# A change to a kernel

A Trainium2 kernel in raw Bass. Each change is traced through the code before it is run; then its result is given, and at the end why.

## The inputs

From the reference program:

~~~python
D_MODEL = 1024
BATCH = 1
SEQ = 1024
DEPTH = 1
DEC_BATCH = 8
DEC_SEQ = 4
PAST_LEN = 2048
PAGE_SIZE = 128
GLA_HEADS = 4
GLA_DK = D_MODEL // 8
GLA_DV = D_MODEL // 4
GLA_RANK = 16
GLA_TAU = 16.0
GLA_CHUNK = 64
DIL_GROUPS = ((128, 1), (512, 4), (2048, 16))
N_DIL = 3
DIL_HEADS = 4
DIL_HD = D_MODEL // 8
MEM_LEN = 256
MEM_HEADS = 4
MEM_HD = D_MODEL // 8
ROPE_THETA = 10000.0
PEER_HEADS = 8
PEER_NKEYS = 128
PEER_N = PEER_NKEYS * PEER_NKEYS
PEER_DKEY = D_MODEL // 4
PEER_TOPK = 16
PEER_BLOCK = 128
N_BRANCH = 3
EPS = 1e-6
NEG = -1e30
IN_SIZES = (GLA_HEADS * GLA_DK, GLA_HEADS * GLA_DK, GLA_HEADS * GLA_DV, GLA_HEADS * GLA_DV,
            GLA_RANK, N_DIL * 3 * DIL_HEADS * DIL_HD, MEM_HEADS * MEM_HD, N_BRANCH * D_MODEL)
W_IN_COLS = sum(IN_SIZES)
kernel_name = "hybrid_gla_dilated_peer_step"
_drawn_inputs = setup_inputs
def setup_inputs(seed: int = 0) -> dict:
    key = jax.random.key(seed)
    ks = iter(jax.random.split(key, 64))
    f32 = jnp.float32
    def nrm(shape, scale=1.0):
        return jax.random.normal(next(ks), shape, f32) * scale
    def gain(dim):
        return 1.0 + 0.02 * jax.random.normal(next(ks), (dim,), f32)
    d = D_MODEL
    inp = {}
    inp["x_prompt"] = nrm((BATCH, SEQ, d))
    inp["x_sample"] = nrm((DEC_BATCH, DEC_SEQ, d))
    inp["mem_prompt"] = nrm((BATCH, MEM_LEN, d))
    inp["state_gla"] = nrm((DEC_BATCH, GLA_HEADS, GLA_DK, GLA_DV))
    for gi, (wd, r) in enumerate(DIL_GROUPS):
        wb = min(wd, PAST_LEN)
        inp["cache_dil_k%d" % gi] = nrm((DEC_BATCH, wb, DIL_HEADS, DIL_HD))
        inp["cache_dil_v%d" % gi] = nrm((DEC_BATCH, wb, DIL_HEADS, DIL_HD))
    inp["cache_mem_k"] = nrm((DEC_BATCH, MEM_LEN, MEM_HEADS, MEM_HD))
    inp["cache_mem_v"] = nrm((DEC_BATCH, MEM_LEN, MEM_HEADS, MEM_HD))
    inp["ln1_g"] = gain(d)
    inp["w_in"] = nrm((d, W_IN_COLS), d ** -0.5)
    inp["gla_wg2"] = nrm((GLA_RANK, GLA_HEADS * GLA_DK), GLA_RANK ** -0.5)
    inp["gla_bg"] = nrm((GLA_HEADS * GLA_DK,), 0.1)
    inp["gla_onorm_g"] = gain(GLA_DV)
    inp["dil_qn_g"] = gain(DIL_HD)
    inp["dil_kn_g"] = gain(DIL_HD)
    inp["mem_norm_g"] = gain(d)
    inp["w_mem_kv"] = nrm((d, 2 * MEM_HEADS * MEM_HD), d ** -0.5)
    inp["mem_qn_g"] = gain(MEM_HD)
    inp["mem_kn_g"] = gain(MEM_HD)
    inp["w_br_gla"] = nrm((GLA_HEADS * GLA_DV, d), (GLA_HEADS * GLA_DV) ** -0.5)
    inp["w_br_dil"] = nrm((DIL_HEADS * DIL_HD, d), (DIL_HEADS * DIL_HD) ** -0.5)
    inp["w_br_mem"] = nrm((MEM_HEADS * MEM_HD, d), (MEM_HEADS * MEM_HD) ** -0.5)
    inp["w_out"] = nrm((d, d), d ** -0.5)
    inp["ln2_g"] = gain(d)
    inp["peer_wq"] = nrm((d, PEER_HEADS * PEER_DKEY), d ** -0.5)
    inp["peer_keys"] = nrm((PEER_HEADS, 2, PEER_NKEYS, PEER_DKEY // 2), (PEER_DKEY // 2) ** -0.5)
    inp["peer_u"] = nrm((PEER_N, d), d ** -0.5)
    inp["peer_v"] = nrm((PEER_N, d), 0.5)
    return inp
def setup_inputs(seed=0):
    import zlib
    import numpy as np
    out = dict(_drawn_inputs(seed))
    spreads = {}
    factors = {'gla_onorm_g': 7.258,
     'dil_qn_g': 21.159,
     'dil_kn_g': 9.018,
     'mem_norm_g': 2.828,
     'mem_qn_g': 6.124,
     'mem_kn_g': 3.298,
     'ln2_g': 4.059}
    for name, (base, spread) in spreads.items():
        noise = np.random.default_rng([zlib.crc32(name.encode()), seed]).standard_normal(out[name].shape)
        drawn = base * np.exp(spread * noise) if base else spread * noise
        out[name] = __import__('jax').numpy.asarray(drawn.astype(out[name].dtype))
    for name, factor in factors.items():
        out[name] = (out[name] * factor).astype(out[name].dtype)
    return out
~~~

## The kernel

This version passes the check below. Parts that the changes do not touch are left out, as marked.

~~~python
P = 128
D = 1024
KD = D // P
SEQ, DEC_B, DEC_T = 1024, 8, 4
NS = DEC_B * DEC_T
NT = SEQ // P
ROWS = SEQ + NS
H = 4
DK, DV, RANK = 128, 256, 16
NG = 3
MEM = 256
C_Q, C_K, C_V, C_R, C_A = 0, 512, 1024, 2048, 3072
C_DIL = C_A + RANK
C_QM = C_DIL + NG * 3 * 512
C_GATE = C_QM + 512
COLS = C_GATE + 3 * D
WINDOWS = ((128, 1), (512, 4), (2048, 16))
CACHES = [(f"d{kv}{g}", WINDOWS[g][0], g) for g in range(NG) for kv in "kv"]
PH, NKEY, TOPK, NEXP = 8, 128, 16, 128
PEER_ROWS = NKEY * NKEY
EPS = 1e-6
NEG = -1e30
TABLES = "natural_log_exp_and_others"
def stage_semaphores(nc, ctx, tag, held=()):
    taken = list(held)
    def sem(name):
        taken.append(nc.alloc_semaphore(tag + name))
        return taken[-1]
    def give_back():
        nc.clear_and_free_semaphores(taken)
        nc.all_engine_barrier()
    ctx.callback(give_back)
    return sem
def project(nc, d):
    import concourse.bass as bass
    from concourse import mybir
    from contextlib import ExitStack
    fp32, f32r, ACT, ALU = mybir.dt.float32, mybir.dt.float32r, mybir.ActivationFunctionType, mybir.AluOpType
    CW = 470
    CHUNKS = COLS // CW
    tiles = [(P * t, P, False) for t in range(NT)] + [(SEQ, NS, False)] + [(P * t, P, True) for t in range(2)]
    XT = NT + 1
    QUARTERS = P // NS
    QW = -(-CW // QUARTERS)
    Q_AT = [min(q * QW, CW - QW) for q in range(QUARTERS)]
    UV = 1024
    d["uv"] = nc.dram_tensor("scratch_uv", (PEER_ROWS, 2 * D), fp32, kind="Internal").ap()
    BANKS = 6
    STEPS = 2 * XT
    USES = STEPS // BANKS
    MW = 256
    MCHUNKS = D // MW
    PARTS = ((0, 0), (0, 1), (1, 0))
    with ExitStack() as ctx:
        sb = lambda n, s, t=fp32: ctx.enter_context(nc.sbuf_tensor("pj_" + n, s, t))
        sem = stage_semaphores(nc, ctx, "pj_")
        xin = sb("xin", [P, 2, D])
        xn = sb("xn", [P, 2, D])
        g1, gm = sb("g1", [P, D]), sb("gm", [P, D])
        ident = sb("ident", [P, P])
        stat = sb("stat", [P, 3, len(tiles)])
# ... lines 62 to 69 stand in the diff
        spare = zo[:].rearrange("p b c -> p (b c)")
        sq = spare[:, 0:D]
        x_at = [xin[:, 0], xin[:, 1], spare[:, D:2 * D]]
        HELD, SPLIT_AT = XT, 5
        EARLY = 9
        ps = ctx.enter_context(nc.psum_tensor("pj_ps", [P, 8, 512], fp32))
        consts_in, eps_set = sem("consts_in"), sem("eps_set")
        x_in = [sem(f"x_in{i}") for i in range(3)]
        square_done, log_done, rms_done, xn_done = sem("square"), sem("log"), sem("rms"), sem("xn_done")
        halves_done, hi_out, lo_out = sem("halves_done"), sem("hi_out"), sem("lo_out")
        w_in = [sem(f"w_in{c}") for c in range(2)]
        nS_out = sem("nS_out")
        product_done = sem("product_done")
        bank_out = [sem(f"bank_out{i}") for i in range(BANKS)]
        stored = [sem(f"stored{i}") for i in range(BANKS)]
        cache_moved, table_moved = sem("cache_moved"), sem("table_moved")
        w_hi_done, w_lo_done = sem("w_hi_done"), sem("w_lo_done")
        block = ctx.enter_context(nc.Block())
        w_dram = d["w_in"].rearrange("(k p) n -> p k n", p=P)
        wm_dram = d["w_mem_kv"].rearrange("(k p) n -> p k n", p=P)
        def uses(s):
            return USES * CHUNKS // 2 + s // BANKS
        def sample(s):
            return s % XT == XT - 1
        def stores(bank, first, last):
            return sum(QUARTERS if sample(s) else 1 for s in range(first, last) if s % BANKS == bank)
        def stored_by(bank, i, s):
            return i * (16 * stores(bank, 0, STEPS)) + 16 * (1 + stores(bank, 0, s))
        def stored_mem(s):
            return stored_by(s % BANKS, CHUNKS // 2, 0) + 16 * (s // BANKS)
        def memory_weights(c):
            return xin[:].rearrange("p b (k n) -> p (b k) n", n=MW) if c == 1 else w[:, c % 2, :, 0:MW]
        def parts_for(tile):
            row, n, mem = tiles[tile]
            return (nmT if mem else nT)[:, :, :, row:row + n], n
        @block.sync
        def _(sp):
            def load_x(t):
                row, n, mem = tiles[t]
                if t >= 3:
                    sp.wait_ge(xn_done, t - 2)
                src = d["mem_prompt"][row:row + n, :] if mem else d["x"][0][row:row + n, :] if row < SEQ else d["x"][1]
                sp.dma_start(x_at[t % 3][0:n], src).then_inc(x_in[t % 3], 16)
            load_x(0)
            sp.dma_start(g1[:], d["ln1_g"].partition_broadcast(P)).then_inc(consts_in, 16)
            load_x(1)
            sp.dma_start(ident[:], d["ident"]).then_inc(consts_in, 16)
            load_x(2)
            sp.dma_start(gm[:], d["mem_norm_g"].partition_broadcast(P)).then_inc(consts_in, 16)
            for s in stored:
                sp.sem_inc(s, 16)
            for t in range(3, len(tiles)):
                load_x(t)
            with sp.Fori(0, CHUNKS // 2) as i:
                for s in range(STEPS):
                    c, t = divmod(s, XT)
                    row, n, _ = tiles[t]
                    sp.wait_ge(bank_out[s % BANKS], i * USES + s // BANKS + 2)
                    if sample(s):
                        for q, at in enumerate(Q_AT):
                            skip = q * QW - at
                            sp.dma_start(d["z"][row:row + n, bass.ds(i * 2 * CW + (c * CW + q * QW), QW - skip)],
                                         zo[q * NS:(q + 1) * NS, s % BANKS, skip:QW]).then_inc(stored[s % BANKS], 16)
                    else:
                        sp.dma_start(d["z"][row:row + n, bass.ds(i * 2 * CW + c * CW, CW)],
                                     zo[0:n, s % BANKS, 0:CW]).then_inc(stored[s % BANKS], 16)
            for s in range(2 * MCHUNKS):
                c, t = divmod(s, 2)
                sp.wait_ge(bank_out[s % BANKS], uses(s) + 2)
                sp.dma_start(d["zm"][P * t:P * t + P, c * MW:(c + 1) * MW], zo[:, s % BANKS, 0:MW]).then_inc(stored[s % BANKS], 16)
            for s in range(2 * MCHUNKS, 2 * MCHUNKS + BANKS):
                sp.wait_ge(stored[s % BANKS], stored_mem(s))
        @block.gpsimd
        def _(pool):
            pool.wait_ge(x_in[1], 16)
            for c in range(2):
                pool.dma_start(w[:, c], w_dram[:, :, c * CW:(c + 1) * CW]).then_inc(w_in[c], 16)
            with pool.Fori(1, CHUNKS // 2) as i:
                for c in range(2):
                    pool.wait_ge(w_lo_done, i * 2 + c)
                    pool.wait_ge(product_done, i * STEPS + (c - 1) * XT)
                    pool.dma_start(w[:, c], w_dram[:, :, bass.ds(i * 2 * CW + c * CW, CW)]).then_inc(w_in[c], 16)
            for c in range(MCHUNKS):
                pool.wait_ge(w_lo_done, CHUNKS + c)
                pool.wait_ge(product_done, STEPS * CHUNKS // 2 - (XT if c < MCHUNKS - 1 else 0))
                pool.dma_start(memory_weights(c), wm_dram[:, :, c * MW:(c + 1) * MW]).then_inc(w_in[c % 2], 16)
        def half(h, n):
            return slice(4 * h, 4 * h + 4), ps[:, 6 + h, :].rearrange("p (k t) -> p k t", k=4)[:, :, 0:n]
        def take_hi(act, t):
            dst, n = parts_for(t)
            for h in range(2):
                ks, src = half(h, n)
                act.wait_ge(halves_done, 2 * t + h + 1)
                if n == NS:
                    nc.scalar.copy(nS[:, ks], src).then_inc(nS_out, 1)
                nc.scalar.copy(dst[:, 0, ks], src).then_inc(hi_out, 1)
        def take_lo(dve, t):
            dst, n = parts_for(t)
            for h in range(2):
                ks, src = half(h, n)
                dve.wait_ge(hi_out, 2 * t + h + 1)
# ... lines 171 to 180 stand in the diff
            act.wait_ge(product_done, STEPS * CHUNKS // 2 + 2 * (c - 1))
            nc.scalar.copy(w_hi[:, slot, :, 0:MW], memory_weights(c)).then_inc(w_hi_done, 1)
        def split_memory_lo(dve, c):
            slot = c % 2
            dve.wait_ge(w_hi_done, CHUNKS + c + 1)
            nc.vector.tensor_tensor(w_lo[:, slot, :, 0:MW], memory_weights(c), w_hi[:, slot, :, 0:MW], ALU.subtract).then_inc(w_lo_done, 1)
        def copies(eng, parity, i, copy, split):
            for s in range(STEPS):
                if s % XT == 4:
                    c = s // XT
                    split(eng, i * 2 + c + 1, (c + 1) % 2, i + (c + 1) // 2)
                if s % 2 == parity:
                    n = tiles[s % XT][1]
                    eng.wait_ge(product_done, i * STEPS + s + 1)
                    eng.wait_ge(stored[s % BANKS], stored_by(s % BANKS, i, s))
                    if sample(s):
                        copy(zo[:, s % BANKS, 0:QW], ps[:, s % BANKS, 0:QW]).then_inc(bank_out[s % BANKS], 1)
                    else:
                        copy(zo[0:n, s % BANKS, 0:CW], ps[0:n, s % BANKS, 0:CW]).then_inc(bank_out[s % BANKS], 1)
        def memory_copies(eng, parity, copy, split):
            for s in range(2 * MCHUNKS):
                if s % 2 == parity:
                    if s // 2 < MCHUNKS - 1:
                        split(eng, s // 2 + 1)
                    eng.wait_ge(product_done, STEPS * CHUNKS // 2 + s + 1)
                    eng.wait_ge(stored[s % BANKS], stored_mem(s))
                    copy(zo[:, s % BANKS, 0:MW], ps[:, s % BANKS, 0:MW]).then_inc(bank_out[s % BANKS], 1)
        @block.scalar
        def _(act):
            nc.scalar.preload_act_table_set(TABLES)
            act.wait_ge(eps_set, 1)
            def root(t):
                row, n, mem = tiles[t]
                act.wait_ge(x_in[t % 3], 16 * (t // 3 + 1))
                if t:
                    act.wait_ge(square_done, t)
                squares = sq
                if t >= HELD:
                    act.wait_ge(halves_done, 2 * (t - 1))
                    squares = xn[:, t % 2]
                nc.scalar.activation(squares[0:n, :], x_at[t % 3][0:n], ACT.Square,
                                     accum_out=stat[0:n, 0, t:t + 1]).then_inc(square_done, 1)
                act.wait_ge(square_done, t + 1)
                nc.scalar.activation(stat[0:n, 1, t:t + 1], stat[0:n, 0, t:t + 1], ACT.Ln,
                                     bias=eps[0:n, :], scale=1.0 / D).then_inc(log_done, 1)
                act.wait_ge(log_done, t + 1)
                nc.scalar.activation(stat[0:n, 2, t:t + 1], stat[0:n, 1, t:t + 1], ACT.Exp,
                                     scale=-0.5).then_inc(rms_done, 1)
            root(0)
            for t in range(1, HELD):
                root(t)
                take_hi(act, t - 1)
                if t == SPLIT_AT:
                    split_hi(act, 0, 0, 0)
            take_hi(act, HELD - 1)
            for b in range(0, BANKS, 2):
                act.sem_inc(bank_out[b], 1)
            def join_tables(first, n):
                for t, name in enumerate(("peer_u", "peer_v")):
                    act.dma_start(d["uv"][bass.ds(first, n), t * D:(t + 1) * D], d[name][bass.ds(first, n), :]).then_inc(table_moved, 16)
            with act.Fori(0, DEC_B) as i:
                join_tables(i * UV, UV)
                for name, wd, _ in CACHES:
                    old = d[f"cache_{name[:-1].replace('d', 'dil_')}{name[-1]}"][bass.ds(i, 1)]
                    kept = old[:, DEC_T:wd, :].rearrange("b w n -> (b w n)").rearrange("(s x) -> s x", s=P)
                    new = d[f"{name}_s"][bass.ds(i, 1)][:, 0:wd - DEC_T, :].rearrange("b w n -> (b w n)").rearrange("(s x) -> s x", s=P)
                    act.dma_start(new, kept).then_inc(cache_moved, 16)
                copies(act, 0, i, nc.scalar.copy, split_hi)
            def last_joins(first, last):
                with act.Fori(first, last) as i:
                    join_tables(i * (2 * UV) - DEC_B * UV, 2 * UV)
                    copies(act, 0, i, nc.scalar.copy, split_hi)
            root(HELD)
            root(HELD + 1)
            last_joins(DEC_B, EARLY)
            take_hi(act, HELD)
            last_joins(EARLY, EARLY + 1)
            take_hi(act, HELD + 1)
            last_joins(EARLY + 1, CHUNKS // 2)
            memory_copies(act, 0, nc.scalar.copy, split_memory_hi)
            act.wait_ge(cache_moved, 16 * DEC_B * len(CACHES))
            act.wait_ge(table_moved, 16 * 2 * (CHUNKS // 2))
        @block.vector
        def _(dve):
            nc.vector.memset(eps[:], EPS).then_inc(eps_set, 1)
            dve.sem_inc(w_lo_done, 1)
            dve.wait_ge(consts_in, 48)
            def normed(t):
                row, n, mem = tiles[t]
                dve.wait_ge(rms_done, t + 1)
                if t >= 2:
                    dve.wait_ge(halves_done, 2 * (t - 1))
                gain = gm if mem else g1
                nc.vector.scalar_tensor_tensor(out=xn[0:n, t % 2, :], in0=x_at[t % 3][0:n],
                                               scalar=stat[0:n, 2, t:t + 1], in1=gain[0:n, :],
                                               op0=ALU.mult, op1=ALU.mult).then_inc(xn_done, 1)
            def later_copies(first, last):
                with dve.Fori(first, last) as i:
                    copies(dve, 1, i, nc.vector.tensor_copy, split_lo)
            normed(0)
            for t in range(1, HELD):
                normed(t)
                take_lo(dve, t - 1)
                if t == SPLIT_AT:
                    split_lo(dve, 0, 0, 0)
            take_lo(dve, HELD - 1)
            for b in range(1, BANKS, 2):
                dve.sem_inc(bank_out[b], 1)
            later_copies(0, DEC_B)
            normed(HELD)
            normed(HELD + 1)
            later_copies(DEC_B, EARLY)
            take_lo(dve, HELD)
            later_copies(EARLY, EARLY + 1)
            take_lo(dve, HELD + 1)
            later_copies(EARLY + 1, CHUNKS // 2)
            memory_copies(dve, 1, nc.vector.tensor_copy, split_memory_lo)
        @block.tensor
        def _(pe):
            pe.wait_ge(consts_in, 48)
            def turned(t):
                row, n, mem = tiles[t]
                pe.wait_ge(xn_done, t + 1)
                for h in range(2):
                    if t:
                        pe.wait_ge(lo_out, 2 * t - 1 + h)
                    for k in range(4):
                        last = nc.tensor.transpose(ps[:, 6 + h, P * k:P * k + n],
                                                   xn[0:n, t % 2, P * (4 * h + k):P * (4 * h + k + 1)],
                                                   ident[0:n, 0:n])
                    last.then_inc(halves_done, 1)
            for t in range(HELD):
                turned(t)
            pe.wait_ge(lo_out, 2 * HELD)
            def product(out, rows, weights):
                for m, (a, b) in enumerate(PARTS):
                    for k in range(KD):
                        last = nc.tensor.matmul(out, rows(a, k), weights(b, k), start=(m == 0 and k == 0), stop=(m == 2 and k == KD - 1))
                last.then_inc(product_done, 1)
            def quarters(bank, c):
                for k in range(KD):
                    for q, at in enumerate(Q_AT):
                        last = nc.tensor.matmul(ps[q * NS:(q + 1) * NS, bank, 0:QW], nS[:, k, :], w[:, c, k, at:at + QW],
                                                start=(k == 0), stop=(k == KD - 1), skip_group_check=True)
                last.then_inc(product_done, 1)
            pe.wait_ge(nS_out, 2)
            def chunk_pairs(first, last):
                with pe.Fori(first, last) as i:
                    for s in range(STEPS):
                        c, t = divmod(s, XT)
                        row, n, _ = tiles[t]
                        if t == 0:
                            pe.wait_ge(w_lo_done, i * 2 + c + 2)
                        pe.wait_ge(bank_out[s % BANKS], i * USES + s // BANKS + 1)
# ... lines 335 to 341 stand in the diff
            turned(HELD + 1)
            chunk_pairs(EARLY + 1, CHUNKS // 2)
            pe.wait_ge(lo_out, 2 * len(tiles))
            for s in range(2 * MCHUNKS):
                c, t = divmod(s, 2)
                if t == 0:
                    pe.wait_ge(w_lo_done, CHUNKS + c + 2)
                pe.wait_ge(bank_out[s % BANKS], uses(s) + 1)
                product(ps[:, s % BANKS, 0:MW], lambda a, k: nmT[:, a, k, P * t:P * t + P], lambda b, k: (w_hi, w_lo)[b][:, c % 2, k, 0:MW])
class Signal:
    def __init__(self, sem, per=1):
        self.sem, self.per = sem, per
    def prime(self, eng):
        eng.sem_inc(self.sem, 2 * self.per)
    def at(self, turn, done=None, back=0):
        return turn * self.per + (2 - back) * self.per + (self.per if done is None else done)
def gla(nc, d):
    import concourse.bass as bass
    from concourse import mybir
    from contextlib import ExitStack
    fp32, ACT, ALU = mybir.dt.float32, mybir.ActivationFunctionType, mybir.AluOpType
    SUB = 16
    NSUB = P // SUB
    BLK = 2 * SUB
    NBLK = P // BLK
    LATER = [P - BLK * (n + 1) for n in range(NBLK - 1)]
    FAR = sum(LATER)
    TAU = 16.0
    CAP = 70.0 * TAU
    with ExitStack() as ctx:
        sb = lambda n, s: ctx.enter_context(nc.sbuf_tensor("gl_" + n, s, fp32))
        pb = lambda n, s: ctx.enter_context(nc.psum_tensor("gl_" + n, s, fp32))
        sem = stage_semaphores(nc, ctx, "gl_")
        signals = []
        def signal(n, per=1):
            signals.append(Signal(sem(n), per))
            return signals[-1]
        ident, causal = sb("ident", [P, P]), sb("causal", [P, P])
        wg2, bg = sb("wg2", [RANK, 512]), sb("bg", [P, H])
        gn = sb("gn", [P, DV])
        eps, ones = sb("eps", [P, 1]), sb("ones", [P, P])
        qk, v = sb("qk", [P, 2, 2 * H, DK]), sb("v", [P, 2, H, DV])
        r, a = sb("r", [P, 2, H * DV]), sb("a", [P, NT, RANK])
        aT = sb("aT", [RANK, P])
        qkT = sb("qkT", [P, 2 * H, P])
        x0, x1, x2 = sb("x0", [P, H, P]), sb("x1", [P, H, P]), sb("x2", [P, H, P])
        b2 = sb("b", [P, 2, H, P])
        ref = sb("ref", [P, H, NSUB])
        eb2, eq, ek = sb("eb", [P, 2, H, P]), sb("eq", [P, H, P]), sb("ek", [P, H, P])
        qs, qin2, kin = sb("qs", [P, H, P]), sb("qin", [P, 2, H, P]), sb("kin", [P, H, P])
        kinT = sb("kinT", [P, H, DK])
        kx, kb, qx = sb("kx", [P, H, NBLK, 2, BLK]), sb("kb", [P, H, P]), sb("qx", [P, H, FAR])
        A = sb("A", [P, H, P])
        S = sb("S", [P, H, DV])
        sq, stat = sb("sq", [P, H, DV]), sb("stat", [P, 3, H])
        er, u = sb("er", [P, H * DV]), sb("u", [P, H * DV])
        og = sb("og", [P, 2, H * DV])
        ps_t, ps_g, ps_a = pb("ps_t", [P, 2 * H, P]), pb("ps_g", [P, H, P]), pb("ps_a", [P, H, P])
        ps_k, ps_o = pb("ps_k", [P, 2 * H, P]), pb("ps_o", [P, H, DV])
        ps_kv = ps_k[:, :, :].rearrange("p (h two) t -> p h (two t)", two=2)
        consts_in, set_up, cleared = sem("consts_in"), sem("set_up"), sem("cleared")
        zeroed = sem("zeroed")
        a_in = sem("a_in")
        qk_in, vr_in = [sem(f"qk_in{i}") for i in range(2)], [sem(f"vr_in{i}") for i in range(2)]
        stored = [sem(f"stored{i}") for i in range(2)]
        a_t, a_out, gate = signal("a_t"), signal("a_out"), signal("gate")
        qk_t, qk_out = signal("qk_t"), signal("qk_out", 2)
        x0_done, neg_done, abs_done = signal("x0_done"), signal("neg_done"), signal("abs_done")
        exp_done, ln_done, lg_done = signal("exp_done"), signal("ln_done"), signal("lg_done")
        b_done, ref_done, dq_done, dk_done = signal("b_done"), signal("ref_done"), signal("dq_done"), signal("dk_done")
        eb_done, eq_done, ek_done = signal("eb_done"), signal("eq_done"), signal("ek_done")
        qs_done, qin_done, kin_done = signal("qs_done"), signal("qin_done"), signal("kin_done")
        kx_sub, kx_min, kx_exp = signal("kx_sub"), signal("kx_min"), signal("kx_exp")
        far_sub, kb_exp, qx_exp = signal("far_sub"), signal("kb_exp"), signal("qx_exp")
        kb_done, qx_done = signal("kb_done"), signal("qx_done")
        kx_done, scores, A_done = signal("kx_done"), signal("scores"), signal("A_done")
        kin_t, kinT_out = signal("kin_t"), signal("kinT_out")
        o_done, kv_done, S_done = signal("o_done"), signal("kv_done"), signal("S_done")
        sq_done, lnv_done, rms_done, u_done = signal("sq_done"), signal("lnv_done"), signal("rms_done"), signal("u_done")
        er_done, er1_done, sig_done = signal("er_done"), signal("er1_done"), signal("sig_done")
# ... lines 422 to 427 left out
        def _(sp):
# ... lines 429 to 448 left out
            with nc.allow_non_contiguous_dma(reason="16 numbers of each row, once"):
# ... lines 450 to 497 left out
        def _(act):
            nc.scalar.preload_act_table_set(TABLES)
            act.wait_ge(set_up, 3)
            def narrow(t):
                act.wait_ge(a_t.sem, a_t.at(t))
                nc.scalar.copy(aT[:], ps_g[0:RANK, 0, :]).then_inc(a_out.sem, 1)
# ... lines 504 to 513 left out
            def turned(t):
# ... lines 515 to 518 left out
                nc.scalar.copy(qkT[:, H:, :], ps_t[:, H:, :]).then_inc(qk_out.sem, 1)
# ... lines 520 to 531 left out
            def turned_back(t):
                act.wait_ge(kin_t.sem, kin_t.at(t))
                nc.scalar.copy(kinT[:], ps_k[:, 0:H, :]).then_inc(kinT_out.sem, 1)
# ... lines 535 to 570 left out
        def _(dve):
# ... lines 572 to 584 left out
            def running_sums(t):
                dve.wait_ge(neg_done.sem, neg_done.at(t))
                dve.wait_ge(ln_done.sem, ln_done.at(t))
                nc.vector.tensor_tensor(x2[:], x2[:], x1[:], ALU.subtract).then_inc(lg_done.sem, 1)
# ... lines 589 to 594 left out
            def near_spans(t):
# ... lines 596 to 600 left out
                nc.vector.tensor_tensor(eq[:].rearrange("p h (s t) -> p (h s) t", t=SUB),
                                        b.rearrange("p h (s t) -> p (h s) t", t=SUB),
                                        ref[:].rearrange("p h s -> p (h s)").unsqueeze(2).to_broadcast([P, H * NSUB, SUB]),
                                        ALU.subtract).then_inc(dq_done.sem, 1)
# ... lines 605 to 608 left out
            def far_spans(t):
                b = b2[:, t % 2]
                dve.wait_ge(scores.sem, scores.at(t, back=1))
                nc.vector.tensor_tensor(both, ref[:].rearrange("p h (n c) -> p (h n) c", c=2).unsqueeze(3).to_broadcast([P, H * NBLK, 2, BLK]),
                                        near(b), ALU.subtract).then_inc(kx_sub.sem, 1)
# ... lines 614 to 616 left out
                nc.vector.tensor_tensor(kb[:].rearrange("p h (n t) -> p (h n) t", t=BLK),
                                        ends[:, :, BLK - 1:BLK].to_broadcast([P, H * NBLK, BLK]), ends, ALU.subtract)
                for n in range(NBLK - 1):
                    first = BLK * (n + 1)
                    last = nc.vector.tensor_tensor(qx[:, :, far[n]], b[:, :, first:], b[:, :, first - 1:first].to_broadcast([P, H, LATER[n]]),
                                                   ALU.subtract)
                last.then_inc(far_sub.sem, 1)
                dve.wait_ge(kin_done.sem, kin_done.at(t, back=1))
                nc.vector.tensor_tensor(ek[:], b[:, :, P - 1:P].to_broadcast([P, H, P]), b,
                                        ALU.subtract).then_inc(dk_done.sem, 1)
# ... lines 627 to 737 left out
def gla_sample(nc, d):
# ... lines 739 to 743 left out
    B, T = DEC_B, DEC_T
    with ExitStack() as ctx:
        sb = lambda n, s: ctx.enter_context(nc.sbuf_tensor("gs_" + n, s, fp32))
# ... lines 747 to 829 left out
        def _(act):
# ... lines 831 to 835 left out
            nc.scalar.copy(aT[:], a_v).then_inc(a_out, 1)
            act.wait_ge(qk_t, 1)
            nc.scalar.mul(qkT[:, 0].rearrange("p h t -> p (h t)"), qkT_v[:, 0:P], DK ** -0.5).then_inc(qk_out, 1)
            nc.scalar.copy(qkT[:, 1].rearrange("p h t -> p (h t)"), qkT_v[:, P:2 * P]).then_inc(qk_out, 1)
# ... lines 840 to 852 left out
            nc.scalar.copy(kinT[:], kinT_v).then_inc(kinT_out, 1)
# ... lines 854 to 871 left out
        def _(dve):
# ... lines 873 to 881 left out
            nc.vector.tensor_tensor(x2[:], x2[:], x1[:], ALU.subtract).then_inc(lg_done, 1)
# ... lines 883 to 889 left out
            nc.vector.tensor_tensor(ek[:].rearrange("p h (q t) -> p (h q) t", t=T),
                                    last_b[:, :, T - 1:T].to_broadcast([P, H * B, T]), last_b, ALU.subtract).then_inc(dk_done, 1)
# ... lines 892 to 958 left out
def attend(nc, d, group):
# ... lines 960 to 966 left out
    wo = d["wo"] = d["hold_wo"].enter_context(nc.sbuf_tensor("wo", [P, KD, D], fp32))
    wb = d["wb"] = d["hold_wb"].enter_context(nc.sbuf_tensor("wb", [P, 2 * KD, D], fp32))
# ... lines 969 to 999 left out
    with ExitStack() as ctx:
        sb = lambda n, s: ctx.enter_context(nc.sbuf_tensor("at_" + n, s, fp32))
# ... lines 1002 to 1015 left out
        og, ogT, br = sb("og", [P, 2, D]), sb("ogT", [P, KD, P]), sb("br", [P, 2, D])
# ... lines 1017 to 1156 left out
        def _(act):
# ... lines 1158 to 1171 left out
            def turned(u):
                after(act, t_done, u)
                after(act, scores, u - 1)
                if not is_key(u):
                    nc.scalar.copy(qT[:], ps_t[:, 0:H]).then_inc(qT_out.sem, 1)
                if is_dil(u):
                    nc.scalar.copy(kT[:, u % 2], ps_t[:, H:]).then_inc(kT_out.sem, 1)
                if is_key(u):
                    nc.scalar.copy(kTm[:, u - KEYS], ps_t[:, 0:H]).then_inc(kT_out.sem, 1)
# ... lines 1181 to 1192 left out
            def turned_weights(u):
# ... lines 1194 to 1196 left out
                nc.scalar.copy(pT[:, :, w], ps_p[:, :, w]).then_inc(pT_out.sem, 1)
            def turned_branch(t, half):
# ... lines 1199 to 1201 left out
                nc.scalar.copy(ogT[:, 4 * half:4 * half + 4, 0:width(t)],
                               ps_b[:].rearrange("p (k t) -> p k t", k=4)[:, :, 0:width(t)]).then_inc(ogT_out, 1)
            def branch_out(t, half):
# ... lines 1205 to 1207 left out
                nc.scalar.copy(br[0:width(t), t % 2, 512 * half:512 * half + 512], ps_b[0:width(t)]).then_inc(br_out, 1)
# ... lines 1209 to 1295 left out
        def _(pe):
# ... lines 1297 to 1343 left out
            def branch_product(t, half, ks):
# ... lines 1345 to 1350 left out
                for k in ks:
                    last = nc.tensor.matmul(ps_b[0:width(t)], ogT[:, k, 0:width(t)], wb[:, k, 512 * half:512 * half + 512],
                                            start=(k == 0), stop=(k == KD - 1))
                    if k == KD - 1:
# ... lines 1355 to 1381 left out
def decode_rows(nc, d):
# ... lines 1383 to 1387 left out
    B, T = DEC_B, DEC_T
# ... lines 1389 to 1394 left out
    with ExitStack() as ctx:
        sb = lambda n, s: ctx.enter_context(nc.sbuf_tensor("de_" + n, s, fp32))
# ... lines 1397 to 1437 left out
        def load(eng, caches, mem, b, j):
            row = lambda a: a[bass.ds(b, 1), :, :].rearrange("a m n -> (a m) n")
            eng.dma_start(kv[:, j, 0, :], row(caches[0])).then_inc(kv_in[j], 16)
            for g in (1, 2):
                src = row(caches[g]).rearrange("(m r) n -> m r n", m=P)[:, 0:T, :]
                eng.dma_start(kv[:, j, 1 + T * (g - 1):1 + T * g, :], src).then_inc(kv_in[j], 16)
            eng.dma_start(kv[:, j, NU - 2:NU, :], row(mem).rearrange("(k m) n -> m k n", k=2)).then_inc(kv_in[j], 16)
# ... lines 1445 to 1535 left out
        def copy_transposed(eng, i, j, u, copy):
            n = j * NU + u
            eng.wait_ge(t_done.sem, t_done.at(i, n + 1))
            copy(kT[:, n % 2], ps_t[:, n % 2, :].rearrange("p (h k) -> p h k", h=H)).then_inc(T_out[n % 2].sem, 1)
        @block.scalar
        def _(act):
# ... lines 1542 to 1552 left out
            nc.scalar.copy(yT[:, 0:16, :], ps_t[:, 0, :].rearrange("p (h t) -> p h t", t=NS)).then_inc(st("yT"), 1)
            nc.scalar.copy(yT[:, 16:28, :], ps_t[:, 1, 0:384].rearrange("p (h t) -> p h t", t=NS)).then_inc(st("yT"), 1)
            for i in range(0, B // 2):
                for j in range(2):
                    for u in range(NU):
                        if (j * NU + u) % 2 == 0:
                            copy_transposed(act, i, j, u, nc.scalar.copy)
# ... lines 1560 to 1569 left out
            nc.scalar.copy(pT[:], ps_x[:, 0:5, :]).then_inc(st("pT"), 1)
            nc.scalar.copy(pnT[:], ps_t[0:NS, 0, 0:NG * P].rearrange("p (g c) -> p g c", g=NG)).then_inc(st("pT"), 1)
            act.wait_ge(v_used.sem, v_used.at(B // 2 - 1))
            nc.scalar.copy(o[:], ps_o[:, 0:2 * P].rearrange("p (n e) -> p n e", n=2)).then_inc(st("o_out"), 1)
        @block.vector
        def _(dve):
# ... lines 1576 to 1614 left out
            nc.vector.tensor_scalar(lse[:], lse[:], wsum[:, 0:1], None, ALU.subtract).then_inc(st("lse_m"), 1)
# ... lines 1616 to 1687 left out
def merge(nc, d):
# ... lines 1689 to 1696 left out
    BANKS = 4
    N = NT + 1
    with d["hold_wb"], ExitStack() as ctx:
        sb = lambda n, s: ctx.enter_context(nc.sbuf_tensor("mg_" + n, s, fp32))
# ... lines 1701 to 1707 left out
        ps_a, ps_b = pb("ps_a", [P, 2, 8, P]), pb("ps_b", [P, BANKS, 512])
# ... lines 1709 to 1773 left out
        def _(act):
            def turned(t):
# ... lines 1776 to 1782 left out
                nc.scalar.copy(aT[:, j, :, 0:n], ps_a[:, j, :, 0:n]).then_inc(aT_out, 1)
# ... lines 1784 to 1788 left out
        def _(dve):
            def mixed(t):
# ... lines 1791 to 1799 left out
                nc.vector.tensor_tensor(lse[:, j], lse[:, j], wide(lm[:, 0]), ALU.subtract).then_inc(lsub, 1)
# ... lines 1801 to 1812 left out
            def gating(t):
# ... lines 1814 to 1819 left out
                for q in range(NPRD):
# ... lines 1821 to 1827 left out
                    nc.vector.tensor_tensor(t2[0:n, c], ps_b[0:n, i % BANKS], g, ALU.mult).then_inc(gated, 1)
# ... lines 1829 to 1838 left out
        def _(pe):
# ... lines 1840 to 1849 left out
            def branches(t):
                j, n = t % 2, width(t)
                for q in range(NPRD):
# ... lines 1853 to 1858 left out
                    if i >= BANKS:
                        pe.wait_ge(gated, i - BANKS + 1)
                    for k in range(k0, k1):
                        last = nc.tensor.matmul(ps_b[0:n, i % BANKS], aT[:, j, k, 0:n], wb[:, KD + k, 512 * c:512 * c + 512],
# ... lines 1863 to 1868 left out
def experts(nc, d):
# ... lines 1870 to 1878 left out
    SLOTS = 8
# ... lines 1880 to 1882 left out
    with d["hold_wo"], ExitStack() as ctx:
        sb = lambda n, s, t=fp32: ctx.enter_context(nc.sbuf_tensor("ex_" + n, s, t))
# ... lines 1885 to 1887 left out
        wq, keysT = sb("wq", [P, KD, PH * 256]), sb("keysT", [P, 2 * PH, NKEY])
        rows = sb("rows", [P, SLOTS, 2 * D])
        wo, mT, g2 = d["wo"], sb("mT", [P, KD, P]), sb("g2", [P, D])
        n2u, n2T = sb("n2u", [P, 2, D]), sb("n2T", [P, KD, P])
# ... lines 1892 to 1894 left out
        top, top_at = sb("top", [P, 2, K]), sb("top_at", [P, 2, K], u32)
# ... lines 1896 to 1904 left out
        ps_y, ps_t = pb("ps_y", [P, 2, D]), pb("ps_t", [P, KD, P])
# ... lines 1906 to 1985 left out
        def _(act):
            def turned_merged(tile):
# ... lines 1988 to 1991 left out
                nc.scalar.copy(mT[:, :, 0:n], ps_t[:, :, 0:n]).then_inc(mT_out, 1)
# ... lines 1993 to 2001 left out
            def turned_rows(turn):
# ... lines 2003 to 2006 left out
                nc.scalar.copy(n2T[:, :, 0:width(tile)], ps_t[:, :, 0:width(tile)]).then_inc(n2T_out, 1)
            def queries(turn):
# ... lines 2009 to 2011 left out
                nc.scalar.copy(qT[:], ps_q[:, 2 * P:] if packs(turn) else ps_q[:, 0:2 * P]).then_inc(qT_out, 1)
            def packed_queries(turn):
                act.wait_ge(qs_done, turn - NT * PH + 1)
                act.wait_ge(s_done, turn)
                nc.scalar.copy(qT[:], ps_q[:, 0:2 * P]).then_inc(qs_out, 1)
            def scores(turn):
# ... lines 2018 to 2021 left out
                nc.scalar.copy(sc[:, turn % 2], ps_s[:, 0:2 * NKEY].rearrange("p (c k) -> p c k", c=2)).then_inc(s_out, 1)
# ... lines 2023 to 2044 left out
            def outputs(tile):
# ... lines 2046 to 2049 left out
                nc.scalar.copy(yo[0:n], ps_y[0:n, tile % 2]).then_inc(y_done, 1)
            turned_merged(0)
            for g in range(2):
                act.wait_ge(keys_t, g + 1)
                nc.scalar.copy(keysT[:, 8 * g:8 * g + 8].rearrange("p g k -> p (g k)"), ps_y[:, g]).then_inc(keys_out, 1)
# ... lines 2055 to 2088 left out
        def _(dve):
# ... lines 2090 to 2095 left out
            def route(turn, part):
# ... lines 2097 to 2132 left out
                elif part == 7:
# ... lines 2134 to 2137 left out
                    nc.vector.tensor_scalar(ex[:], best[:], best[:, 0:1], None, ALU.subtract).then_inc(ex_in, 1)
# ... lines 2139 to 2168 left out
            def dot(turn, k):
# ... lines 2170 to 2177 left out
                row = rows[:, p % SLOTS, 0:D]
                nc.vector.tensor_tensor_reduce(out=row, in0=row, in1=n2u[:, tile % 2], scale=1.0, scalar=0.0, op0=ALU.mult,
# ... lines 2180 to 2215 left out
        def _(pe):
            pe.wait_ge(ident_in, 16)
            def turn_merged(tile):
# ... lines 2219 to 2222 left out
                for k in range(KD):
                    last = nc.tensor.transpose(ps_t[:, k, 0:n], n2u[0:n, j, k * P:(k + 1) * P], ident[0:n, 0:n])
                last.then_inc(m_t, 1)
            def out_product(tile, part):
                n = width(tile)
                c, k = divmod(part, KD)
# ... lines 2229 to 2232 left out
                last = nc.tensor.matmul(ps_t[0:n, 4 * c:4 * c + 4].rearrange("p k t -> p (k t)"), mT[:, k, 0:n], wo[:, k, 512 * c:512 * c + 512],
                                        start=(k == 0), stop=(k == KD - 1))
                if part == 2 * KD - 1:
                    last.then_inc(h_prod, 1)
            turn_merged(0)
            for part in range(2 * KD):
# ... lines 2239 to 2246 left out
            def turn_rows(turn):
# ... lines 2248 to 2250 left out
                for k in range(KD):
                    last = nc.tensor.transpose(ps_t[:, k, 0:n], n2u[0:n, tile % 2, k * P:(k + 1) * P], ident[0:n, 0:n])
                last.then_inc(n2_t, 1)
            def queries(turn, halves=(0, 1)):
# ... lines 2255 to 2262 left out
                for c in halves:
                    for k in range(KD):
                        last = nc.tensor.matmul(ps_q[:, c * P:(c + 1) * P], wq[:, k, head * 256 + c * P:head * 256 + (c + 1) * P], n2T[:, k],
                                                start=(k == 0), stop=(k == KD - 1))
                if 1 in halves:
                    last.then_inc(q_done, 1)
            def packed_queries(turn, ks):
# ... lines 2270 to 2273 left out
                for k in ks:
                    for i, head in enumerate(heads_of(turn)):
                        last = nc.tensor.matmul(ps_q[i * NS:(i + 1) * NS, 0:2 * P], n2T[:, k, 0:NS], wq[:, k, head * 256:(head + 1) * 256],
                                                start=(k == 0), stop=(k == KD - 1), skip_group_check=True)
                if KD - 1 in ks:
# ... lines 2279 to 2353 left out
def constants():
# ... lines 2355 to 2364 left out
    row = np.tile(np.arange(NS), H)[:, None]
    dec = np.zeros((P, NG, P + NS), f)
    dec[:, 0, :P] = allow(k >= row % DEC_T)
    dec[:, 0, P:] = allow((t // DEC_T == row // DEC_T) & (t <= row))
    dec[:, 1:, P:] = allow(t == row)[:, None, :]
# ... lines 2370 to 2416 left out
~~~

## The check

Each version is built for the chip and then run in the instruction-level simulator with its race detector on. The run must end, and the outputs must be finite and agree with the reference within bounds. A version can fail by a data race, a semaphore race, a deadlock, NaN or inf, wrong values, a read of memory that it has not written, or a refusal by the build. The simulator fills memory that was never written with NaN and refuses most reads of bytes that still belong to an earlier tile.

## Change 1, to the kernel above

~~~diff
--- before.py
+++ after.py
@@ -62,8 +62,8 @@
         eps = sb("eps", [P, 1])
         nT = sb("nT", [P, 2, KD, ROWS], f32r)
         nmT = sb("nmT", [P, 2, KD, MEM], f32r)
-        w_hi = sb("w_hi", [P, 2, KD, CW], f32r)
-        w_lo = sb("w_lo", [P, 2, KD, CW], f32r)
+        w_hi = sb("w_hi", [P, 2, KD, 480], f32r)
+        w_lo = sb("w_lo", [P, 2, KD, 472], f32r)
         w = sb("w", [P, 2, KD, CW])
         nS = sb("nS", [P, KD, NS])
         zo = sb("zo", [P, BANKS, CW])
@@ -171,10 +171,10 @@
                 nc.vector.tensor_tensor(dst[:, 1, ks], src, dst[:, 0, ks], ALU.subtract).then_inc(lo_out, 1)
         def split_hi(act, chunk, slot, turn):
             act.wait_ge(w_in[slot], turn * 16 + 16)
-            nc.scalar.copy(w_hi[:, slot], w[:, slot]).then_inc(w_hi_done, 1)
+            nc.scalar.copy(w_hi[:, slot, :, 0:CW], w[:, slot]).then_inc(w_hi_done, 1)
         def split_lo(dve, chunk, slot, turn):
             dve.wait_ge(w_hi_done, chunk + 1)
-            nc.vector.tensor_tensor(w_lo[:, slot], w[:, slot], w_hi[:, slot], ALU.subtract).then_inc(w_lo_done, 1)
+            nc.vector.tensor_tensor(w_lo[:, slot, :, 0:CW], w[:, slot], w_hi[:, slot, :, 0:CW], ALU.subtract).then_inc(w_lo_done, 1)
         def split_memory_hi(act, c):
             slot = c % 2
             act.wait_ge(w_in[slot], (CHUNKS + c) // 2 * 16 + 16)
@@ -335,7 +335,7 @@
                         if sample(s):
                             quarters(s % BANKS, c)
                         else:
-                            product(ps[0:n, s % BANKS, 0:CW], lambda a, k: nT[:, a, k, row:row + n], lambda b, k: (w_hi, w_lo)[b][:, c, k, :])
+                            product(ps[0:n, s % BANKS, 0:CW], lambda a, k: nT[:, a, k, row:row + n], lambda b, k: (w_hi, w_lo)[b][:, c, k, 0:CW])
             chunk_pairs(0, EARLY)
             turned(HELD)
             chunk_pairs(EARLY, EARLY + 1)
~~~

### Trace

1. The diff, hunk by hunk.
 - Hunk 1: `w_hi` becomes `[P, 2, KD, 480]` and `w_lo` `[P, 2, KD, 472]`, both f32r. Each was `CW` = 470 wide.
 - Hunk 2: `split_hi` writes `w_hi[:, slot, :, 0:CW]`. `split_lo` reads that slice and writes `w_lo[:, slot, :, 0:CW]`.
 - Hunk 3: `product`'s weight lambda in `chunk_pairs` returns `(w_hi, w_lo)[b][:, c, k, 0:CW]`. No semaphore or PSUM line changes.

2. Does the stage still fit in SBUF? Bytes per partition:
 - `xin` 2·1024·4 = 8192, `xn` 8192, `g1` 4096, `gm` 4096, running total 24576.
 - `ident` 512, `stat` 3·11·4 = 132, `eps` 4: 25224.
 - `nT` 2·8·1056·4 = 67584: 92808. `nmT` 2·8·256·4 = 16384: 109192.
 - `w_hi` 2·8·480·4 = 30720: 139912. `w_lo` 2·8·472·4 = 30208: 170120.
 - `w` 2·8·470·4 = 30080: 200200. `nS` 1024: 201224. `zo` 6·470·4 = 11280: 212504.

3. The Trainium skill's SBUF page gives 224 KiB active less a 16 KiB descriptor scratch, about 208 KiB, which is 212992 bytes. The remainder is 488 bytes. If sizes were rounded up to 32 bytes, `stat` adds 28, `eps` 28 and `zo` 16, giving 212576 and leaving 416. The old total was 211736, so growth is 768. `wo` and `wb` are allocated only in `attend`, through `d["hold_wo"]` and `d["hold_wb"]`. Any small tensor the builder holds for itself is not printed; on the printed allocations the sum fits, narrowly.

4. Do the operand shapes agree in the split? `w[:, slot]` is [128, 8, 470], contiguous. `w_hi[:, slot, :, 0:CW]` is [128, 8, 470] with row step 480, and the `w_lo` slice has row step 472. Element (k, n) lands at k·480 + n and k·472 + n of its slot, up to 7·480 + 469 = 3829 < 3840 and 7·472 + 469 = 3773 < 3776. The three operands of `tensor_tensor` all have 8·470 elements; partitions come from dim 0, and the later dims are element steps within the row. No slot spills into the next.

5. Are the padding columns ever read, being unwritten? Readers of `w_hi` and `w_lo` are: `split_lo` over 0:CW, `product` over 0:CW, `split_memory_lo` over 0:MW, and the memory product over 0:MW. `quarters` reads `w` at `at:at + QW`: QW = 118, last `at` = 352, ending at 470, and `w` keeps its shape. Columns 470–479 and 470–471 have no reader, so their NaN stays put.

6. Does the matmul operand remain legal? Each `(c, k, 0:CW)` slice is 470 contiguous f32r elements at a 4-byte aligned start: for `w_hi` at (c·8 + k)·1920 bytes, for `w_lo` at (c·8 + k)·1888. The output is `ps[0:n, s % BANKS, 0:CW]`, 1880 bytes, within a 2048-byte bank. Both split writers still write through the f32r tensors, so the dtype the PE sees is the one the splits produce.

7. Is ordering intact?
 - First trip: `split_hi(act, 0, 0, 0)` waits `w_in[0]` ≥ 16; `split_lo` waits `w_hi_done` ≥ 1 and raises `w_lo_done` from its primed 1 to 2; the PE at i = 0, c = 0 waits `w_lo_done` ≥ 2.
 - Middle: i = 5, s = 4 splits chunk 11 into slot 1, waiting `w_in[1]` ≥ 96. That load itself waited `product_done` ≥ 5·18 − 9·0 = 90, so every product of chunk 9, the slot's previous content, had finished.
 - Last: COLS = 3088 + 4608 + 512 + 3072 = 11280 gives CHUNKS = 24. At i = 11, s = 13 calls chunk 24 into slot 0, which needs `w_in[0]` = 13·16 = 208, the first memory load (12 loads before it). It writes all 470 columns of `w[:, 0]`, while only 256 were reloaded; the rest are chunk 22's, already written. The reader takes 0:MW.

8. Could the new row gaps create an overlap the old layout avoided? Slots are disjoint in both tensors by step 4, so the waits of step 7 cover the same pairs of accesses.

9. Weighing: no semaphore count changes, and arithmetic per element is the same. The riskiest new access is the strided f32r write in `split_hi`, closed by readers bounded at 0:CW. The narrowest point is space, 212504 of 212992 bytes. The forecast is a pass, with a refusal for space as the remaining risk.

Verdict before the run: it passes the check (chance of passing: 92 in 100).

### Result

The version passed the check. It also gave the right result on a Trainium2 chip.

## Why change 1 passed

A near version was refused by the build:

~~~text
AssertionError: ran out of SBUF while allocating tensor pj_zo (dt.float32[128, 6, 470]); need 11280B, have 11040B (base=218304, top=229344)
  line 2415, in kernel: build(nc, d)
  line 2392, in build: project(nc, d)
  line 70, in project: zo = sb("zo", [P, BANKS, CW])
  line 55, in <lambda>: sb = lambda n, s, t=fp32: ctx.enter_context(nc.sbuf_tensor("pj_" + n, s, t))
~~~

From that version to this one:

~~~diff
--- before.py
+++ after.py
@@ -63,7 +63,6 @@
         nT = sb("nT", [P, 2, KD, ROWS], f32r)
         nmT = sb("nmT", [P, 2, KD, MEM], f32r)
-        WW = -(-CW // 16) * 16
-        w_hi = sb("w_hi", [P, 2, KD, WW], f32r)
-        w_lo = sb("w_lo", [P, 2, KD, WW], f32r)
+        w_hi = sb("w_hi", [P, 2, KD, 480], f32r)
+        w_lo = sb("w_lo", [P, 2, KD, 472], f32r)
         w = sb("w", [P, 2, KD, CW])
         nS = sb("nS", [P, KD, NS])
~~~

The place where this could most easily have broken is SBUF space. The two weight halves grew, and `zo` is allocated after them. The line that keeps it inside is `w_lo = sb("w_lo", [P, 2, KD, 472], f32r)`.

In the near version, `WW = -(-CW // 16) * 16` gives 480 for both halves. Its message says `zo` needs 11280 bytes and has 11040, with base 218304 and top 229344, so it is 240 bytes short. Making `w_lo` 472 wide saves 2·8·8·4 = 512 bytes. The base then becomes 217792, the space for `zo` 11552, and 272 bytes remain. The message supplies the limit that decides this.

The values hold because every changed access stops at `0:CW`, in the splits and in `product`, and the memory readers stop at `0:MW`. The added columns, 10 per row in `w_hi` and 2 in `w_lo`, are neither written nor read. `quarters` reads `w`, whose shape is unchanged. No wait or increment changed, so the same semaphores guard the same slots.

The trace in hindsight. Steps 2 and 3 decided it, with steps 4 and 5 for the operands.

Step 3: "The remainder is 488 bytes", or 416 after rounding, is too large. The message's top is 229344, 32 below 224 KiB, and its base shows 184 bytes beyond the printed tensors and 16 KiB of scratch. The true remainder is 272. Step 9 repeats the limit "212992".

Step 7: "It writes all 470 columns of `w[:, 0]`" is wrong. `split_hi` reads `w[:, slot]` and writes `w_hi`.

Step 3's doubt about unprinted small tensors is settled: they leave room. The semaphore counts of step 7 recount correctly.

To carry over. When a change widens SBUF tensors in a nearly full stage, add up every tensor in bytes and keep a margin for the builder's padding and reservations, which here together took 216 bytes beyond the printed sizes and the 16 KiB scratch. Then check that every reader stops before the unwritten padding.
